# A change to a kernel

A Trainium2 kernel in raw Bass. Each change is traced through the code before it is run; then its result is given, and at the end why.

## The inputs

From the reference program:

~~~python
D_MODEL = 1024
BATCH = 1
SEQ = 256
DEPTH = 1
PLE_DIM = 256
D_POOL = 512
POOL_WINDOWS = (2, 4, 8, 16)
N_POOL_GROUPS = len(POOL_WINDOWS)
POOL_GROUP = D_POOL // N_POOL_GROUPS
D_ATTN = D_MODEL - D_POOL
N_HEADS = 8
HEAD_DIM = D_ATTN // N_HEADS
MOBA_BLOCK = 256
MOBA_TOPK = 3
Q_CHUNK = 32
NUM_BUCKETS = 32
MAX_DISTANCE = 128
D_FF = 2816
CONV_WIDTH = 3
EPS = 1e-6
D_IN = D_POOL + 3 * D_ATTN
DEPTH_2 = 2
N_MEM = 256
N_MIXERS = 3
HEAD_DIM_2 = 64
MIX_HEADS = 12
MIX_WIDTH = MIX_HEADS * HEAD_DIM_2
XA_HEADS = 4
XA_WIDTH = XA_HEADS * HEAD_DIM_2
OUT_IN = MIX_WIDTH + XA_WIDTH
ROPE_THETA = 500000.0
ROT_DIM = HEAD_DIM_2 // 4
LN_EPS = 1e-5
RMS_EPS = 1e-6
DEEPNORM_ALPHA = (2.0 * DEPTH_2) ** 0.25
DEEPNORM_BETA = (8.0 * DEPTH_2) ** -0.25
NSA_KV_HEADS = 4
NSA_GROUP = MIX_HEADS // NSA_KV_HEADS
NSA_KV_WIDTH = NSA_KV_HEADS * HEAD_DIM_2
CMP_LEN = 32
CMP_STRIDE = 16
CMP_HIDDEN = 128
SEL_BLOCK = 64
SEL_TOPK = 16
WINDOW = 512
NSA_QBLOCK = 32
MLA_Q_RANK = 256
def setup_inputs(seed=0):
    out = dict(first_inputs(seed))
    for name, value in second_inputs(seed + 1).items():
        if name != "x":
            out[name + "_2"] = value
    return out
def setup_inputs(seed=0):
    import zlib
    import numpy as np
    out = dict(_drawn_inputs(seed))
    spreads = {}
    factors = {'conv_b': 3.584,
     'nsa_cmp_pe_2': 6.227,
     'mla_q_norm_2': 8.0,
     'mla_kv_norm_2': 8.0,
     'moe_b_grp_2': 6.314,
     'moe_b_exp_2': 8.0}
    for name, (base, spread) in spreads.items():
        noise = np.random.default_rng([zlib.crc32(name.encode()), seed]).standard_normal(out[name].shape)
        drawn = base * np.exp(spread * noise) if base else spread * noise
        out[name] = __import__('jax').numpy.asarray(drawn.astype(out[name].dtype))
    for name, factor in factors.items():
        out[name] = (out[name] * factor).astype(out[name].dtype)
    return out
~~~

## The kernel

This version passes the check below. Parts that the changes do not touch are left out, as marked.

~~~python
from contextlib import ExitStack
import numpy as np
import concourse.bass as bass
from concourse import mybir
F32 = mybir.dt.float32
F32R = mybir.dt.float32r
I32 = mybir.dt.int32
ALU = mybir.AluOpType
ACT = mybir.ActivationFunctionType
AX = mybir.AxisListType
T, D = 256, 1024
KC = 8
# ... lines 13 to 28 left out
def constants():
    ident = np.eye(128, dtype=np.float32)
# ... lines 31 to 61 left out
C_ID, C_MASK, C_COK, C_INV, C_CNT, C_RANK, C_UP, C_ONE, C_IOTA = 0, 128, 384, 414, 438, 502, 506, 634, 762
C_TWO = C_IOTA + CAP
C_ALL = C_TWO + CAP
BLOCKS = [("g", 0), ("u", 0)]
# ... lines 66 to 68 left out
NHALF = 15
class Banks:
    def __init__(self, psum, full, evac):
        self.psum, self.full_sem, self.evac_sem = psum, full, evac
        self.fills, self.drains, self.at, self.turn, self.size = [0] * 8, [0] * 8, {}, 0, {}
        self.turn_side = 0
    def plan(self, stage, n, banks, own=True):
        self.size[stage] = n
        for i in range(n):
            b = banks[i % len(banks)]
            self.at[stage, i] = (b, self.fills[b], self.drains[b])
            self.fills[b] += own
            self.drains[b] += 1
    def work(self, stage, n, own=True):
        self.plan(stage, n, [(self.turn + i) % 4 for i in range(4)], own)
        self.turn = (self.turn + n) % 4
    def side(self, stage, n):
        self.plan(stage, n, [4 + (self.turn_side + i) % 4 for i in range(4)])
        self.turn_side = (self.turn_side + n) % 4
    def ap(self, stage, i):
        return self.psum[self.at[stage, i][0]]
# ... lines 90 to 92 left out
    def full(self, stage, i):
        b, f, _ = self.at[stage, i]
        return self.full_sem[b], f + 1
    def sem_full(self, stage, i):
        return self.full_sem[self.at[stage, i][0]]
    def sem_empty(self, stage, i):
        return self.evac_sem[self.at[stage, i][0]]
    def empty(self, stage, i):
        b, _, d = self.at[stage, i]
        return self.evac_sem[b], d + 1
    def all_empty(self, stage):
        last = {}
        for i in range(self.size[stage]):
            last[self.at[stage, i][0]] = self.empty(stage, i)
        return list(last.values())
# ... lines 108 to 119 left out
def build(nc, ins, out, const, onehot, scratch):
    ctx = ExitStack()
    with ctx:
        def sb(name, shape, dt=F32):
            return ctx.enter_context(nc.sbuf_tensor(name, shape, dt))
        def sem(name):
            return ctx.enter_context(nc.semaphore(name))
# ... lines 127 to 151 left out
        s_msq, s_mnorm, s_mrope, s_qr, s_kp = (sem(f"s_{n}") for n in ("msq", "mnorm", "mrope", "qr", "kp"))
# ... lines 153 to 157 left out
        psum = [ctx.enter_context(nc.psum_tensor(f"ps{i}", [128, 512], F32)) for i in range(8)]
        B = Banks(psum, [sem(f"s_full{i}") for i in range(8)], [sem(f"s_evac{i}") for i in range(8)])
# ... lines 160 to 168 left out
            hTr, yTr = (same.enter_context(nc.sbuf_tensor(n, [128, KC, T], F32R)) for n in ("hTr", "yTr"))
        hT = sb("hT", [128, KC, T])
# ... lines 171 to 173 left out
        colv = sb("colv", [128, 112])
# ... lines 175 to 187 left out
        ident = cst[:, C_ID:C_ID + 128]
# ... lines 189 to 201 left out
        PSC, QN, KN, CW, CB, NROWS = 16, 20, 22, 23, 89, 111
# ... lines 203 to 246 left out
        pm = ar(2 * 672).rearrange("p (t n) -> p t n", t=2)
        cqT = ar(2 * T).rearrange("p (c t) -> p c t", c=2)
        ckT = ar(T).rearrange("p (c t) -> p c t", c=1)
        xqT2 = ar(2 * T).rearrange("p (c t) -> p c t", c=2)
        hf_ = hT[:, :, :].rearrange("p c t -> p (c t)")
        qks = [[a.rearrange("p (t h d) -> p t h d", t=2, h=4) for a in (ar(768), hf_[:, k * 768:k * 768 + 768])]
               for k in range(2)]
        trq = [ar(64).rearrange("p (h d) -> p h d", h=4) for _ in range(4)]
        vm = ar(2 * 768).rearrange("p (t h d) -> p t h d", t=2, h=12)
        qT3 = ar(12 * T).rearrange("p (h t) -> p h t", h=12)
        kT3 = ar(12 * T).rearrange("p (h t) -> p h t", h=12)
# ... lines 258 to 272 left out
        gmax, gs, m1, m2, rk = (sm(2) for _ in range(5))
# ... lines 274 to 348 left out
        def slot_of(name):
            return slots[name_of[name] % 3]
# ... lines 351 to 353 left out
        def first_piece(name):
            return units[name_of[name]]["pieces"][0]
        def used(p, c):
            return s_pc, 2 * p + 1 + c
# ... lines 358 to 374 left out
        for stage in ("rows", "rb", "pe"):
            B.side(stage, 1)
        for stage in ("q", "k", "v"):
# ... lines 378 to 389 left out
        for stage, n in (("mk1", 1), ("h2a", 2), ("mv1", 2), ("h2b", 2)):
# ... lines 391 to 399 left out
        for stage, n in (("kc", 6), ("ks", 3), ("ch0", 1), ("ch1", 1), ("qt", 3), ("cc0", 1), ("cc1", 1), ("kt", 1), ("cs", 2),
                         ("kw", 3), ("xq", 1), ("pt", 6)):
            B.side(stage, n)
        attention_tiles(1, 32, 8)
        B.work("oa", 4, own=False)
        def moe_tiles(i):
            for t in range(2):
                B.work(f"xr{i}{t}", 2)
                B.work(f"lg{i}{t}", 1)
            B.work(f"lt{i}", 1)
            B.work(f"ct{i}", 1)
            settled[f"moe{i}"] = list(B.drains)
            B.plan(f"mo{i}", 4, [4, 5, 6, 7], own=False)
# ... lines 413 to 427 stand in the diff
            jobs = []
            for p in range(heads // 2):
                for t in range(2):
                    for half in range(2):
                        j = make(2 * p + half, t)
                        j.update(t=t, half=half, pair=p0 + p)
# ... lines 434 to 443 left out
        def nsa(h, t):
            mk, w = msk(t)
            r, c, kv = 64 * (h % 2), h // 2, h // 3
            q = qT2[r:r + 64, c, t * 128:t * 128 + 128]
            return dict(
                S=[(q, ksT[r:r + 64, kv + 1 - h % 2, 0:w], w, mk),
# ... lines 450 to 454 left out
        def mla(h, t):
            mk, w = msk(t)
# ... lines 457 to 464 left out
        attn = [pair_jobs(8, moba), pair_jobs(12, nsa) + pair_jobs(4, cross(0, xqT), 6),
                pair_jobs(12, mla) + pair_jobs(4, cross(1, xqT2), 6)]
        tiles, count = [0], 0
        for jobs in attn:
            for j in jobs:
                j.update(J=count, q0=tiles[-1], todo=[(q, s) for q, sp in enumerate(j["S"]) for s in range(sp[2] // 128)])
                tiles.append(tiles[-1] + len(j["S"]))
# ... lines 472 to 474 left out
        def prob(J):
            return units_p[J // 2 % 4][:, J % 2 * 512:J % 2 * 512 + 512]
        def unit_probs(u0, nq, w):
# ... lines 478 to 483 stand in the diff
            def consumed(name):
                if name in stage_of:
                    return B.full(*stage_of[name])
                return s_cut, units[name_of[name]]["pieces"][1]
            names = list(name_of)
            def load(name, wait=True):
# ... lines 490 to 492 left out
                for dst, src in units[u]["parts"]:
                    e.dma_start(dst(slots[u % 3]), src).then_inc(s_w[u % 3], 16)
# ... lines 495 to 532 left out
            e.wait_ge(*B.full("h2a", 1))
            e.wait_ge(*B.full("h2b", 1))
# ... lines 535 to 537 left out
            def expert_half(i, n):
                src = half_source(i, n)
                c = src.shape[1]
                dst = halves[n % NHALF].rearrange("p (c n) -> p c n", c=c)
                e.dma_start(dst, src).then_inc(s_wh[n % NHALF], 16)
            def expert_loads(i, held, after):
# ... lines 544 to 568 left out
                with e.Else():
                    for n in range(NHALF, 96):
                        kind, p = BLOCKS[(n - NHALF) // 4]
# ... lines 572 to 588 left out
        def tensor_program(e):
            def claim(stage, i):
                sem_, n = B.free(stage, i)
                if n:
                    e.wait_ge(sem_, n)
                return B.ap(stage, i)
            def await_empty(*stages):
                for stage in stages:
                    for sem_, n in B.all_empty(stage):
                        e.wait_ge(sem_, n)
# ... lines 599 to 605 left out
            def turn_cols(stage, src, c0, chunks, step=128):
                for c in range(0, chunks, 2):
                    bk = claim(stage, c // 2)
                    m = min(2, chunks - c)
                    for q in range(2 * m):
                        cc = c0 + (c + q // 2) * step
                        ins_ = e.transpose(bk[:, q * 128:q * 128 + 128], src[:, q % 2, cc:cc + 128], ident)
                    ins_.then_inc(B.sem_full(stage, c // 2))
# ... lines 614 to 633 left out
            def memory_beside(i, step):
# ... lines 635 to 644 left out
                if step == 3:
                    ins_.then_inc(B.sem_full("kv0", i))
# ... lines 647 to 650 left out
            def cut(p):
                e.wait_ge(s_cut, p + 1)
                return [a[:, 0:piece[p][2]] for a in pieces[p % 4]]
# ... lines 654 to 680 left out
            def out_proj(stage, pair, p0):
                tok3(stage, 0, pair, 512, p0)
                bks = [claim(stage, 2 + t) for t in range(2)]
                for t in range(2):
                    for j in range(4):
                        pc = cut(p0 + 4 + j)
                        for q in range(2):
# ... lines 688 to 698 stand in the diff
                        if u >= 2:
                            old = jobs[2 * u - 3]
                            if old["S"][0][3] is None:
# ... lines 702 to 711 stand in the diff
                        for i in (2 * u - 6, 2 * u - 5):
                            j = jobs[i]
                            bk = claim(f"t{a}", i)
                            e.wait_ge(s_nm, j["J"] + 1)
                            for o, (q, s) in enumerate(j["todo"]):
# ... lines 717 to 722 stand in the diff
                        memory_beside(1, u - 5)
                    if u >= 4:
                        two = jobs[2 * u - 8:2 * u - 6]
                        t = two[0]["t"]
                        if t == 0:
                            claim(f"o{a}", two[0]["pair"])
                        if a == 1 and u == 4:
                            await_empty("pt")
                        ob = B.ap(f"o{a}", two[0]["pair"])
                        for i in (2 * u - 8, 2 * u - 7):
                            e.wait_ge(*B.empty(f"t{a}", i))
                        mm = [[(j["v"][q][s], Tr[j["J"] % 4][:, o * 128:o * 128 + 128]) for o, (q, s) in enumerate(j["todo"])]
# ... lines 735 to 745 left out
            await_empty("h1")
# ... lines 747 to 750 left out
            e.transpose(bk[:, 0:NROWS], rows[0:NROWS, :], ident[0:NROWS, 0:NROWS]).then_inc(B.sem_full("rows", 0))
            bk = claim("rb", 0)
            e.wait_ge(s_relx, 1)
            e.matmul(bk[0:8, 0:384], relx[0:33, :], oh[0:33, :], start=True, stop=True).then_inc(B.sem_full("rb", 0))
            bk = claim("pe", 0)
            e.transpose(bk[:, 0:32], pes[0:32, :], ident[0:32, 0:32]).then_inc(B.sem_full("pe", 0))
# ... lines 757 to 762 left out
            await_empty("memT")
            attention(0)
            e.wait_ge(s_small, 16 * 11)
            for g in range(4):
                bk = claim("mix", g)
                e.wait_ge(s_mix, g + 1)
                e.matmul(bk[:, 0:256], wpool[:, g, :], uT[:, g, :], start=True, stop=True).then_inc(B.sem_full("mix", g))
            await_empty("o0", "mix")
# ... lines 771 to 825 left out
            for kv in range(2):
                for c in range(0, 5, 2):
# ... lines 828 to 830 left out
                    for q in range(2 * m):
                        c0 = 704 + kv * 256 + (c + q // 2) * 64
# ... lines 833 to 932 left out
            def few_tokens(i, s):
# ... lines 934 to 943 left out
                def project(kind, p, bank):
                    for ab in range(2):
                        e.wait_ge(s["xb" if ab else "xa"], p + 1)
                        for ee in range(2):
                            e.wait_ge(*half_loaded(i, half_number(kind, p, ee, ab)))
                        for c in range(4):
                            for ee in range(2):
                                k = 4 * ab + c
                                o = k * 128 + ee * 64
                                ins_ = e.matmul(bank[64 * ee:64 * ee + 64, :], xgs[p % 2][:, o:o + 64],
                                                half_view(kind, p, ee, ab)[:, c, :], start=(k == 0), stop=(k == 7))
                        ins_.then_inc(s["wf"])
# ... lines 956 to 1012 left out
            def many_tokens(i, s):
# ... lines 1014 to 1030 left out
                for ex in range(16):
                    p, ee = ex // 2, ex % 2
                    for kind in "gu":
                        for ab in range(2):
                            e.wait_ge(*half_loaded(i, half_number(kind, p, ee, ab)))
# ... lines 1036 to 1056 left out
            e.wait_ge(s_join, 4)
            for t in range(2):
                e.wait_ge(s_x[t], 5)
                turn_row("x4", 2 * t, t, x)
# ... lines 1061 to 1068 stand in the diff
                ins_ = e.transpose(bk[:, q * 128:q * 128 + 128], pm[:, q % 2, (q // 2) * 128:(q // 2) * 128 + 128], ident)
            ins_.then_inc(B.sem_full("cq", 0))
            bk = claim("ck", 0)
# ... lines 1072 to 1114 stand in the diff
            experts(1)
        def vector_program(e):
            own, root, hi, job_tile = Own(s_dve), Tally(), Tally(), Tally()
            def settle():
                e.wait_ge(s_dve, own.n)
            def evac(stage, i, dst, src, scale=None, full=None):
                e.wait_ge(*(full or B.full(stage, i)))
                if scale is None:
                    e.tensor_copy(dst, src).then_inc(B.sem_empty(stage, i))
                else:
                    e.tensor_scalar(dst, src, scale, None, ALU.mult).then_inc(B.sem_empty(stage, i))
            def low(stage, i, dst, src, high, scale=None):
                e.wait_ge(s_hi, hi.next())
                if scale is None:
                    e.tensor_tensor(dst, src, high.bitcast(F32), ALU.subtract).then_inc(B.sem_empty(stage, i))
                else:
                    e.scalar_tensor_tensor(dst, src, scale, high.bitcast(F32), ALU.mult,
                                           ALU.subtract).then_inc(B.sem_empty(stage, i))
            def cut(p0, p1):
                for p in range(p0, p1):
                    u, j, m = piece[p]
                    phi, plo = pieces[p % 4]
                    e.wait_ge(s_cast, p + 1)
                    e.tensor_tensor(plo[:, 0:m], slots[u % 3][:, j * m:j * m + m], phi[:, 0:m].bitcast(F32),
                                    ALU.subtract).then_inc(s_cut)
            def inverse_root(dst, src, eps, scale):
                e.tensor_scalar(dst, src, scale, eps, ALU.mult, ALU.add).then_inc(s_var)
# ... lines 1142 to 1162 left out
            def add_stats(stage, i, t, hf, full):
                half = slice(hf * 512, hf * 512 + 512)
                e.wait_ge(*full)
                e.scalar_tensor_tensor(z[:, t, half], x[:, t, half], ALPHA, B.ap(stage, i)[:, :],
                                       ALU.mult, ALU.add).then_inc(B.sem_empty(stage, i))
                e.wait_ge(*B.empty(stage, i))
# ... lines 1169 to 1184 left out
            def rope(x1, x2, k, lo, hi_, heads, tmp, p=128):
                n = hi_ - lo
                c, s = trig[0:p, 0, k, lo:hi_], trig[0:p, 1, k, lo:hi_]
                for _ in heads:
                    c, s = c.unsqueeze(1), s.unsqueeze(1)
                c, s = c.broadcast_to([p, *heads, n]), s.broadcast_to([p, *heads, n])
                settle()
                e.tensor_tensor(tmp[0], x1, c, ALU.mult)
                e.tensor_tensor(tmp[1], x2, s, ALU.mult)
                e.tensor_tensor(tmp[2], x1, s, ALU.mult)
                own.step(e.tensor_tensor(tmp[3], x2, c, ALU.mult))
# ... lines 1196 to 1201 stand in the diff
                for u in range(n + 5):
                    if u < n:
                        ms = unit_stats(jobs[2 * u]["J"] // 2)
                        for i in (2 * u, 2 * u + 1):
                            j = jobs[i]
                            J, nq = j["J"], len(j["S"])
# ... lines 1208 to 1214 stand in the diff
                                    e.tensor_tensor_reduce(L[:, c], b[:, c], mk, 1.0, 3.0e38, ALU.add, ALU.min,
                                                           ms[:, 0, m:m + 1]).then_inc(s_mx)
                                else:
                                    e.tensor_reduce(ms[:, 0, m:m + 1], b[:, c], AX.X, ALU.min).then_inc(s_mx)
                    if 1 <= u <= n:
                        two = jobs[2 * u - 2:2 * u]
                        nq = len(two[0]["S"])
                        ms = unit_stats(two[0]["J"] // 2)
                        e.wait_ge(s_ex, tiles[two[1]["J"] + 1])
                        gates = two[0].get("gates")
                        if gates is None:
                            e.reciprocal(ms[:, 2, 0:2 * nq], ms[:, 1, 0:2 * nq]).then_inc(s_rc)
                        else:
                            own.step(e.reciprocal(ms[:, 2, 0:2 * nq], ms[:, 1, 0:2 * nq]))
# ... lines 1229 to 1234 stand in the diff
                        e.wait_ge(*B.full(f"t{a}", i))
                        if J >= 4:
                            e.wait_ge(s_pv, J - 3)
                        e.tensor_copy(Tr[J % 4][:, 0:w], B.ap(f"t{a}", i)[:, 0:w]).then_inc(B.sem_empty(f"t{a}", i))
# ... lines 1239 to 1357 left out
            for o in range(4):
                t, hf = o // 2, o % 2
                half = slice(hf * 512, hf * 512 + 512)
# ... lines 1361 to 1374 left out
            def rope_heads(t, b0, heads):
                hh = pj[:, t, b0:b0 + heads * 64].rearrange("p (h d) -> p h d", h=heads)
# ... lines 1377 to 1459 left out
            def mixed(stage, gain_loads, p0, ahead):
                cut(p0 + ahead, p0 + 8)
                for t in range(2):
                    add_stats(stage, t, t, 0, used(p0 + 3, t))
                for t in range(2):
                    add_stats(stage, 2 + t, t, 1, (s_pc, 2 * p0 + (16 if t else 9)))
                    layer_norm(t, gain_loads)
# ... lines 1467 to 1542 left out
            def few_tokens(i, s):
# ... lines 1544 to 1550 left out
                def keep(p):
# ... lines 1552 to 1554 left out
                    e.tensor_copy(xgs[p % 2][:, 512:1024], psum[3][:, :]).then_inc(s["xb"])
                def keep_down(p):
# ... lines 1557 to 1559 left out
                    e.tensor_copy(yes[p % 2][:, 512:1024], psum[3][:, :]).then_inc(s["y1"])
# ... lines 1561 to 1563 left out
                for p in range(8):
# ... lines 1565 to 1568 left out
                    e.tensor_tensor(Lb[p % 2][:, :], Lb[p % 2][:, :], psum[1][:, :], ALU.mult).then_inc(s["hm"])
                    if p == 0:
                        for b in (2, 3):
                            e.wait_ge(s["wb"], b + 1)
                            e.tensor_copy((Tb[1], Tb[2])[b - 2][:, :], psum[4 + b][:, :]).then_inc(s["bb"])
# ... lines 1574 to 1576 left out
            def many_tokens(i, s):
                e.wait_ge(s["gh"], 1)
                e.tensor_copy(gT[0:16, :], psum[0][0:16, 0:256]).then_inc(s["mo"])
                for n in range(64):
                    e.wait_ge(s["ua"], n + 1)
                    tm = tms[n % 3]
                    e.tensor_tensor(tm, tm, psum[1 + n % 3][:, 256:512], ALU.mult).then_inc(s["uv"])
            experts(0)
            p0 = first_piece("m0")
            cut(p0, p0 + 2)
# ... lines 1587 to 1596 stand in the diff
                root.next()
            e.wait_ge(s_rstd, root.n)
            for t in range(2):
                for n, (c0, w) in enumerate(((0, 256), (256, 128))):
                    e.tensor_scalar(pm[:, t, c0:c0 + w], pm[:, t, c0:c0 + w], rsm[:, n, t:t + 1], None,
                                    ALU.mult).then_inc(s_mnorm)
            tr = [a[:, 0:16] for a in tmp4]
# ... lines 1604 to 1641 stand in the diff
            def settle():
                e.wait_ge(s_act, own.n)
            def evac(stage, i, dst, src, scale=None, full=None):
                e.wait_ge(*(full or B.full(stage, i)))
                if scale is None:
                    e.copy(dst, src).then_inc(B.sem_empty(stage, i))
                else:
                    e.mul(dst, src, scale).then_inc(B.sem_empty(stage, i))
            def high(stage, i, dst, src, scale=None, full=None):
                e.wait_ge(*(full or B.full(stage, i)))
                if scale is None:
                    e.copy(dst, src).then_inc(s_hi)
                else:
                    e.mul(dst, src, scale).then_inc(s_hi)
# ... lines 1656 to 1659 left out
            def cast(p0, p1):
                for p in range(p0, p1):
                    u, j, m = piece[p]
                    if p == 0:
                        e.wait_ge(s_first, 16)
                    elif j == (0 if u else 2):
                        e.wait_ge(s_w[u % 3], 16 * units[u]["parts_so_far"])
                    if p >= 4:
                        e.wait_ge(s_pc, 2 * (p - 4) + 2)
                    e.copy(pieces[p % 4][0][:, 0:m], slots[u % 3][:, j * m:j * m + m]).then_inc(s_cast)
            def row_squares(t):
                e.activation(z[:, t, :], x[:, t, :], ACT.Square, accum_out=sq[:, t:t + 1]).then_inc(s_sq)
            def half_squares(stage, i, t, hf):
                n = squares.next()
                e.wait_ge(*B.empty(stage, i))
                if n > 1:
# ... lines 1676 to 1681 stand in the diff
                for u in range(n + 5):
                    if u < n:
                        ms = unit_stats(jobs[2 * u]["J"] // 2)
                        for i in (2 * u, 2 * u + 1):
                            j = jobs[i]
                            J, nq = j["J"], len(j["S"])
                            P = prob(J)
                            if u >= 4:
                                e.wait_ge(*B.full(f"t{a}", i - 8))
# ... lines 1691 to 1702 stand in the diff
                        e.wait_ge(*B.full(f"t{a}", i))
                        if J >= 4:
                            e.wait_ge(s_pv, J - 3)
                        e.copy(Tr[J % 4][:, 0:w], B.ap(f"t{a}", i)[:, 0:w]).then_inc(B.sem_empty(f"t{a}", i))
                    if 4 <= u <= n + 3 and jobs[2 * u - 7]["t"]:
                        p = jobs[2 * u - 7]["pair"]
                        high(f"o{a}", p, yTr[:, out_dst + p, :], B.ap(f"o{a}", p)[:, 0:256], None,
                             (s_pv, jobs[2 * u - 7]["J"] + 1))
# ... lines 1711 to 1732 left out
            e.wait_ge(*B.empty("rows", 0))
# ... lines 1734 to 1845 left out
            def experts(i):
# ... lines 1847 to 1861 left out
                with e.Else():
                    many_tokens(i, s)
                    e.drain()
                    e.sem_inc(s_join, 1)
                e.wait_ge(s_join, 4 * i + 4)
            def few_tokens(i, s):
                def keep(p):
# ... lines 1869 to 1871 left out
                    e.copy(xgs[p % 2][:, 0:512], psum[2][:, :]).then_inc(s["xa"])
                def keep_down(p):
# ... lines 1874 to 1876 left out
                    e.copy(yes[p % 2][:, 0:512], psum[2][:, :]).then_inc(s["y0"])
                keep(0)
                for p in range(8):
# ... lines 1880 to 1882 left out
                    e.activation(Lb[p % 2][:, :], psum[0][:, :], ACT.Silu).then_inc(s["sl"])
                    if p:
                        keep_down(p - 1)
                    else:
                        for b in range(2):
                            e.wait_ge(s["wb"], b + 1)
                            e.copy((Pb[2], Tb[0])[b][:, :], psum[4 + b][:, :]).then_inc(s["ba"])
# ... lines 1890 to 1894 left out
                    e.copy(Pb[p % 2][:, :], psum[1][:, :]).then_inc(s["ht"])
                keep_down(7)
            def many_tokens(i, s):
                for ex in range(16):
# ... lines 1899 to 1901 left out
                    e.copy(gbcs[ex % 2], psum[0][:, 0:256]).then_inc(s["y0"])
                    for f in range(4):
# ... lines 1904 to 1907 left out
                        e.activation(tms[n % 3], psum[1 + n % 3][:, 0:256], ACT.Silu).then_inc(s["ua"])
            experts(0)
            p0 = first_piece("m0")
            cast(p0, p0 + 2)
# ... lines 1912 to 1956 stand in the diff
            def gain(i, row):
                e.dma_start(gains[i][:, :], row.partition_broadcast(128)).then_inc(s_g[i], 16)
            def inverse_root(dst):
# ... lines 1960 to 1968 stand in the diff
                    P = unit_probs(U, nq, w)
                    e.drain()
                    e.tensor_tensor(P, P, unit_stats(U)[:, 2, 0:2 * nq].unsqueeze(2).broadcast_to([128, 2 * nq, w]),
                                    ALU.mult).then_inc(s_nm, 2)
            e.drain()
# ... lines 1974 to 1977 left out
            e.drain()
            e.memset(relx[32:33, :], 1.0).then_inc(s_relx)
            e.wait_ge(*B.empty("rb", 0))
            e.dma_start(scratch, rb[0:8, :].unsqueeze(1).broadcast_to([8, 16, 384])).then_inc(s_bias, 16)
# ... lines 1982 to 1985 left out
            for sem_, n in B.all_empty("u"):
                e.wait_ge(sem_, n)
            for g in range(4):
                src = uT[:, g, :]
                for k in range(g + 1):
                    sh = 1 << k
                    dst = (pA, pB)[k % 2]
                    e.drain()
                    e.tensor_copy(dst[:, 0:sh], src[:, 0:sh])
                    e.drain()
                    e.tensor_tensor(dst[:, sh:T], src[:, sh:T], src[:, 0:T - sh], ALU.add)
                    src = dst
                e.drain()
                e.tensor_tensor(src[:, 0:16], src[:, 0:16], cst[:, C_CNT + g * 16:C_CNT + g * 16 + 16], ALU.mult)
                e.drain()
                e.tensor_scalar(src[:, 16:T], src[:, 16:T], 0.5 ** (g + 1), None, ALU.mult)
                e.drain()
# ... lines 2003 to 2013 left out
            for j in range(NJ):
                e.wait_ge(s_h2h, j + 1)
                e.drain()
# ... lines 2017 to 2028 left out
            for hf in range(2):
                half = slice(hf * 512, hf * 512 + 512)
# ... lines 2031 to 2043 left out
            e.drain()
            e.memset(kcB, 0.0).then_inc(s_kcz)
            for a in (0, 320):
                e.drain()
                e.memset(kcp[:, a:a + 64], 0.0).then_inc(s_kcz)
            e.drain()
# ... lines 2050 to 2060 left out
            def experts(i):
# ... lines 2062 to 2064 left out
                with e.If(n <= CAP):
                    e.wait_ge(s["pl"], 2)
                    e.wait_ge(s_gate, i + 1)
                    for t in range(2):
                        e.drain()
# ... lines 2070 to 2072 left out
                    e.drain()
                    e.sem_inc(s_join, 1)
                with e.Else():
                    for n64 in range(64):
# ... lines 2077 to 2081 left out
                        e.drain()
                        e.tensor_tensor(yes[ex % 2][:, f * 256:f * 256 + 256], tms[n64 % 3], gbcs[ex % 2],
                                        ALU.mult).then_inc(s["pl"])
                    e.drain()
# ... lines 2086 to 2088 left out
                    inverse_root(rstd[:, t:t + 1])
                    if t == 0:
                        add_shift(4 + 2 * i, 2 + 2 * i)
            experts(0)
# ... lines 2093 to 2105 stand in the diff
            for t in range(2):
                inverse_root(rstd[:, t:t + 1])
                if t == 0:
                    add_shift(5, 3)
# ... lines 2110 to 2143 left out
        return nc.dram_tensor(name, a.shape, _mybir.dt.from_np(a.dtype), kind="ExternalInput").ap()
# ... lines 2145 to 2153 left out
~~~

## The check

Each version is built for the chip and then run in the instruction-level simulator with its race detector on. The run must end, and the outputs must be finite and agree with the reference within bounds. A version can fail by a data race, a semaphore race, a deadlock, NaN or inf, wrong values, a read of memory that it has not written, or a refusal by the build. The simulator fills memory that was never written with NaN and refuses most reads of bytes that still belong to an earlier tile.

## Change 1, to the kernel above

~~~diff
--- before.py
+++ after.py
@@ -413,15 +413,14 @@
         moe_tiles(0)
         B.work("x4", 4)
         B.work("m", 4, own=False)
-        for stage, n in (("xq2", 1), ("cq", 1), ("ck", 1)):
-            B.work(stage, n)
-        for n in range(6):
-            B.work(f"mp{n}", 2)
-            if n >= 2:
-                B.work(f"mt{n - 2}", 2)
-        for n in (4, 5):
-            B.work(f"mt{n}", 2)
+        for stage, n in (("cq", 1), ("ck", 1)):
+            B.side(stage, n)
+        for stage in ("mp0", "mp1", "mp2", "mp3", "mt0", "mt1"):
+            B.work(stage, 2)
         attention_tiles(2, 32, 8)
+        for stage in ("mt2", "mt3", "mp4", "mp5", "mt4", "mt5"):
+            B.plan(stage, 2, [2, 3])
+        B.plan("xq2", 1, [2])
         B.work("ob", 4, own=False)
         moe_tiles(1)
         def pair_jobs(heads, make, p0=0):
@@ -478,6 +477,10 @@
             return units_p[u0 % 4][:, :].rearrange("p (m s) -> p m s", m=2 * nq)[:, :, 0:w]
         def unit_stats(u0):
             return mrs[u0 % 4]
+        def scores(a, u, half):
+            if a == 2 and u < 12:
+                return psum[u % 2][:, half * 256:half * 256 + 256]
+            return psum[2 * (u % 2) + half]
         def sync_program(e):
             stage_of = {"mk0": ("kv0", 0), "mv0": ("kv0", 1), "mk1": ("mk1", 0), "mv1": ("mv1", 1), "ple": ("ple", 3),
                         "cmp": ("ch1", 0), "uq": ("mp4", 1), "ukv": ("mp5", 1)}
@@ -688,11 +691,54 @@
                             ins_ = three(bks[t][:, :], [a[:, 2 * j + q, t * 128:t * 128 + 128] for a in pair],
                                          [a[:, q * 512:q * 512 + 512] for a in pc], j == 0 and q == 0, j == 3 and q == 1)
                     ins_.then_inc(s_pc, 7 if t else 1)
+            wq_ = slot_of("uq")[:, 0:2304].rearrange("p (c n) -> p c n", c=2)
+            wk_ = slot_of("ukv")[:, 0:1536]
+            def project(n):
+                part, kind = n // 2, n % 2
+                for t in range(2):
+                    bk = claim(f"mp{n}", t)
+                    if kind == 0:
+                        for k in range(2):
+                            ins_ = e.matmul(bk[:, 0:384], cqT[:, k, t * 128:t * 128 + 128],
+                                            wq_[:, k, part * 384:part * 384 + 384], start=(k == 0), stop=(k == 1))
+                    else:
+                        ins_ = e.matmul(bk[:, :], ckT[:, 0, t * 128:t * 128 + 128], wk_[:, part * 512:part * 512 + 512],
+                                        start=True, stop=True)
+                    ins_.then_inc(B.sem_full(f"mp{n}", t))
+            def turn_heads(n):
+                part, kind = n // 2, n % 2
+                src = qks[kind][part % 2]
+                if kind == 0:
+                    e.wait_ge(s_qr, 2 * part + 2)
+                else:
+                    await_empty(f"mp{n}")
+                    e.wait_ge(s_kp, 2 * part + 2)
+                for hh in range(2):
+                    bk = claim(f"mt{n}", hh)
+                    for q in range(4):
+                        h, t = 2 * hh + q // 2, q % 2
+                        ins_ = e.transpose(bk[0:96, q * 128:q * 128 + 128], src[:, t, h, :], ident)
+                    ins_.then_inc(B.sem_full(f"mt{n}", hh))
             def attention(a):
                 jobs = attn[a]
                 n = len(jobs) // 2
                 for b in range(4):
                     e.wait_ge(B.evac_sem[b], settled[a][b])
+                def beside(u):
+                    if u == 1:
+                        turn_heads(2)
+                    elif u == 2:
+                        turn_heads(3)
+                    elif u == 3:
+                        project(4)
+                    elif u == 4:
+                        project(5)
+                    elif u == 5:
+                        turn_heads(4)
+                    elif u == 6:
+                        turn_heads(5)
+                    elif u == 7:
+                        turn_cols("xq2", pm, 416, 2)
                 for u in range(n + 4):
                     if u < n:
                         two = jobs[2 * u:2 * u + 2]
@@ -702,10 +748,16 @@
                                 e.wait_ge(s_ex, tiles[old["J"] + 1])
                             else:
                                 e.wait_ge(s_mx, tiles[old["J"] + 1])
+                        if a == 2 and u == 4:
+                            await_empty("mt2", "mt3")
+                        if a == 2 and u == 8:
+                            await_empty("mt4", "mt5")
+                        if a == 2 and u == 12:
+                            await_empty("xq2")
                         for q in range(len(two[0]["S"])):
                             for j in two:
                                 lq, kk, w, mk = j["S"][q]
-                                ins_ = e.matmul(psum[2 * (u % 2) + j["half"]][:, q * 256:q * 256 + w], lq, kk,
+                                ins_ = e.matmul(scores(a, u, j["half"])[:, q * 256:q * 256 + w], lq, kk,
                                                 start=True, stop=True)
                         ins_.then_inc(s_s, 2)
                     if 3 <= u <= n + 2:
@@ -717,6 +769,8 @@
                                 c = q * 256 + s * 128
                                 ins_ = e.transpose(bk[:, o * 128:o * 128 + 128], prob(j["J"])[:, c:c + 128], ident)
                             ins_.then_inc(B.sem_full(f"t{a}", i))
+                    if a == 2:
+                        beside(u)
                     if a == 0 and u < 4:
                         memory_beside(0, u)
                     if a == 0 and 5 <= u < 9:
@@ -1061,8 +1115,6 @@
             await_empty("x4")
             tok3("m", 0, h1, 512, first_piece("m0"))
             tok3("m", 2, h1, 160, first_piece("m1"))
-            await_empty("m")
-            turn_cols("xq2", pm, 416, 2)
             bk = claim("cq", 0)
             e.wait_ge(s_mnorm, 4)
             for q in range(4):
@@ -1072,43 +1124,15 @@
             for q in range(2):
                 ins_ = e.transpose(bk[:, q * 128:q * 128 + 128], pm[:, q, 256:384], ident)
             ins_.then_inc(B.sem_full("ck", 0))
-            wq_ = slot_of("uq")[:, 0:2304].rearrange("p (c n) -> p c n", c=2)
-            wk_ = slot_of("ukv")[:, 0:1536]
-            def project(n):
-                part, kind = n // 2, n % 2
-                for t in range(2):
-                    bk = claim(f"mp{n}", t)
-                    if kind == 0:
-                        for k in range(2):
-                            ins_ = e.matmul(bk[:, 0:384], cqT[:, k, t * 128:t * 128 + 128],
-                                            wq_[:, k, part * 384:part * 384 + 384], start=(k == 0), stop=(k == 1))
-                    else:
-                        ins_ = e.matmul(bk[:, :], ckT[:, 0, t * 128:t * 128 + 128], wk_[:, part * 512:part * 512 + 512],
-                                        start=True, stop=True)
-                    ins_.then_inc(B.sem_full(f"mp{n}", t))
-            def turn_heads(n):
-                part, kind = n // 2, n % 2
-                src = qks[kind][part % 2]
-                if kind == 0:
-                    e.wait_ge(s_qr, 2 * part + 2)
-                else:
-                    await_empty(f"mp{n}")
-                    e.wait_ge(s_kp, 2 * part + 2)
-                for hh in range(2):
-                    bk = claim(f"mt{n}", hh)
-                    for q in range(4):
-                        h, t = 2 * hh + q // 2, q % 2
-                        ins_ = e.transpose(bk[0:96, q * 128:q * 128 + 128], src[:, t, h, :], ident)
-                    ins_.then_inc(B.sem_full(f"mt{n}", hh))
             e.wait_ge(*loaded("uq"))
             e.wait_ge(*loaded("ukv"))
             await_empty("cq", "ck")
-            for n in range(6):
+            for n in range(4):
                 project(n)
-                if n >= 2:
-                    turn_heads(n - 2)
-            turn_heads(4)
-            turn_heads(5)
+            for n in range(2):
+                turn_heads(n)
+            for i in (2, 3):
+                e.wait_ge(*B.empty("m", i))
             attention(2)
             await_empty("o2")
             out_proj("ob", (yTr, hTr), first_piece("ob0"))
@@ -1196,6 +1220,37 @@
                 settle()
                 own.step(e.tensor_tensor(x1, tmp[0], tmp[1], ALU.subtract))
                 return e.tensor_tensor(x2, tmp[2], tmp[3], ALU.add)
+            def second_queries(part):
+                if part == 2:
+                    e.wait_ge(*B.full("mt0", 1))
+                n = 2 * part
+                evac(f"mp{n}", 1, qks[0][part % 2][:, 1, :, :],
+                     B.ap(f"mp{n}", 1)[:, 0:384].rearrange("p (h d) -> p h d", h=4))
+            def rope_queries(part):
+                qk = qks[0][part % 2]
+                for t in range(2):
+                    e.wait_ge(*B.empty(f"mp{2 * part}", t))
+                    rope(qk[:, t, :, 64:80], qk[:, t, :, 80:96], t, 8, 24, [4], trq).then_inc(s_qr)
+                    e.wait_ge(s_qr, 2 * part + t + 1)
+            def turned_heads(n):
+                part, kind = n // 2, n % 2
+                dst, h0 = (qT3, kT3)[kind], 4 * part + 2
+                evac(f"mt{n}", 1, dst[0:96, h0:h0 + 2, :], B.ap(f"mt{n}", 1)[0:96, :].rearrange("p (h t) -> p h t", h=2),
+                     None if kind else -float(96.0 ** -0.5))
+            def latent_beside(u):
+                if u == 0:
+                    rope_queries(1)
+                elif u == 1:
+                    turned_heads(2)
+                elif u == 2:
+                    turned_heads(3)
+                elif u == 3:
+                    second_queries(2)
+                    rope_queries(2)
+                elif u == 5:
+                    turned_heads(4)
+                elif u == 6:
+                    turned_heads(5)
             def attention(a, out_dst):
                 jobs = attn[a]
                 n = len(jobs) // 2
@@ -1208,7 +1263,7 @@
                             e.wait_ge(s_s, J + 1)
                             if u >= 4:
                                 e.wait_ge(*B.full(f"t{a}", i - 8))
-                            b, L = psum[2 * (u % 2) + j["half"]], prob(J)
+                            b, L = scores(a, u, j["half"]), prob(J)
                             for q, (lq, kk, w, mk) in enumerate(j["S"]):
                                 c, m = slice(q * 256, q * 256 + w), j["half"] * nq + q
                                 if mk is not None:
@@ -1229,6 +1284,8 @@
                             settle()
                             r4 = ms[:, 2, :].rearrange("p (h q) -> p h q", h=2)
                             e.tensor_tensor(r4, r4, gates, ALU.mult).then_inc(s_rc)
+                    if a == 2:
+                        latent_beside(u)
                     if 3 <= u <= n + 2:
                         i = 2 * u - 5
                         J, w = jobs[i]["J"], 128 * len(jobs[i]["todo"])
@@ -1587,10 +1644,9 @@
             for t in range(2):
                 turned_low("x4", 2 * t, t, (hTr, yTr))
             cut(p0 + 2, p0 + 4)
-            for n, (c0, w) in enumerate(((0, 512), (512, 160))):
-                p0 = first_piece(f"m{n}")
-                cut(p0 + 4, p0 + 8)
-                evac("m", 2 * n + 1, pm[:, 1, c0:c0 + w], B.ap("m", 2 * n + 1)[:, 0:w], None, used(p0 + 3, 1))
+            p0 = first_piece("m0")
+            cut(p0 + 4, p0 + 8)
+            evac("m", 1, pm[:, 1, 0:512], B.ap("m", 1)[:, 0:512], None, used(p0 + 3, 1))
             e.wait_ge(s_msq, 4)
             for n, w in enumerate((256, 128)):
                 e.tensor_scalar(rsm[:, n, :], sqm[:, n, :], 1.0 / w, 1e-6, ALU.mult, ALU.add).then_inc(s_var)
@@ -1604,38 +1660,21 @@
             for t in range(2):
                 rope(pm[:, t, 384:400], pm[:, t, 400:416], t, 8, 24, [], tr).then_inc(s_mrope)
                 e.wait_ge(s_mrope, t + 1)
+            p0 = first_piece("m1")
+            cut(p0 + 4, p0 + 6)
+            evac("m", 3, pm[:, 1, 512:672], B.ap("m", 3)[:, 0:160], None, used(p0 + 3, 1))
             e.wait_ge(*B.full("cq", 0))
             for c in range(2):
                 ins_ = e.tensor_scalar(cqT[:, c, :], B.ap("cq", 0)[:, c * 256:c * 256 + 256], colv[:, QN + c:QN + c + 1],
                                        None, ALU.mult)
             ins_.then_inc(B.sem_empty("cq", 0))
-            evac("ck", 0, ckT[:, 0, :], B.ap("ck", 0)[:, 0:256], colv[:, KN:KN + 1])
-            def project(n):
-                part, kind = n // 2, n % 2
-                if kind:
-                    return
-                qk = qks[0][part % 2]
-                if part == 2:
-                    e.wait_ge(*B.full("mt0", 1))
-                evac(f"mp{n}", 1, qk[:, 1, :, :], B.ap(f"mp{n}", 1)[:, 0:384].rearrange("p (h d) -> p h d", h=4))
-                for t in range(2):
-                    e.wait_ge(*B.empty(f"mp{n}", t))
-                    ins_ = rope(qk[:, t, :, 64:80], qk[:, t, :, 80:96], t, 8, 24, [4], trq)
-                    ins_.then_inc(s_qr)
-                    e.wait_ge(s_qr, 2 * part + t + 1)
-            def turned_heads(n):
-                part, kind = n // 2, n % 2
-                dst, h0 = (qT3, kT3)[kind], 4 * part + 2
-                evac(f"mt{n}", 1, dst[0:96, h0:h0 + 2, :], B.ap(f"mt{n}", 1)[0:96, :].rearrange("p (h t) -> p h t", h=2),
-                     None if kind else -float(96.0 ** -0.5))
-            for n in range(6):
-                project(n)
-                if n >= 2:
-                    turned_heads(n - 2)
-            turned_heads(4)
-            turned_heads(5)
+            second_queries(0)
+            rope_queries(0)
+            second_queries(1)
+            turned_heads(0)
+            turned_heads(1)
             attention(2, 0)
-            mixed("ob", 5, first_piece("ob0"), 4)
+            mixed("ob", 5, first_piece("ob0"), 2)
             experts(1)
         def scalar_program(e):
             own, squares = Own(s_act), Tally()
@@ -1676,6 +1715,41 @@
                     e.wait_ge(s_ssq, n - 1)
                 e.activation(Lb[0][:, :], z[:, t, hf * 512:hf * 512 + 512], ACT.Square,
                              accum_out=ss4[:, t, hf:hf + 1]).then_inc(s_ssq)
+            def first_queries(part):
+                if part == 2:
+                    e.wait_ge(*B.full("mt0", 1))
+                n = 2 * part
+                evac(f"mp{n}", 0, qks[0][part % 2][:, 0, :, :],
+                     B.ap(f"mp{n}", 0)[:, 0:384].rearrange("p (h d) -> p h d", h=4))
+            def keys_and_values(part):
+                if part == 2:
+                    e.wait_ge(*B.full("mt1", 1))
+                n = 2 * part + 1
+                for t in range(2):
+                    e.wait_ge(*B.full(f"mp{n}", t))
+                    b4 = B.ap(f"mp{n}", t)[:, :].rearrange("p (h d) -> p h d", h=4)
+                    e.copy(qks[1][part % 2][:, t, :, 0:64], b4[:, :, 0:64])
+                    e.copy(vm[:, t, 4 * part:4 * part + 4, :], b4[:, :, 64:128]).then_inc(B.sem_empty(f"mp{n}", t))
+            def turned_heads(n):
+                part, kind = n // 2, n % 2
+                dst, h0 = (qT3, kT3)[kind], 4 * part
+                evac(f"mt{n}", 0, dst[0:96, h0:h0 + 2, :], B.ap(f"mt{n}", 0)[0:96, :].rearrange("p (h t) -> p h t", h=2),
+                     None if kind else -float(96.0 ** -0.5))
+            def latent_beside(u):
+                if u == 1:
+                    turned_heads(2)
+                elif u == 2:
+                    turned_heads(3)
+                elif u == 3:
+                    first_queries(2)
+                elif u == 4:
+                    keys_and_values(2)
+                elif u == 5:
+                    turned_heads(4)
+                elif u == 6:
+                    turned_heads(5)
+                elif u == 7:
+                    evac("xq2", 0, xqT2, B.ap("xq2", 0)[:, :].rearrange("p (c t) -> p c t", c=2), -0.125)
             def attention(a, out_dst):
                 jobs = attn[a]
                 n = len(jobs) // 2
@@ -1691,12 +1765,14 @@
                             for q, (lq, kk, w, mk) in enumerate(j["S"]):
                                 c, m = slice(q * 256, q * 256 + w), j["half"] * nq + q
                                 e.wait_ge(s_mx, j["q0"] + q + 1)
-                                src = psum[2 * (u % 2) + j["half"]] if mk is None else P
+                                src = scores(a, u, j["half"]) if mk is None else P
                                 e.activation(P[:, c], src[:, c], ACT.Exp, bias=ms[:, 0, m:m + 1], scale=-1.0,
                                              accum_out=ms[:, 1, m:m + 1]).then_inc(s_ex)
                     if a == 0 and u in (4, 9):
                         i = u // 9
                         evac("kv0", i, (mv if i else mkT)[:, 0, :, :], B.ap("kv0", i)[:, :].rearrange("p (c t) -> p c t", c=2))
+                    if a == 2:
+                        latent_beside(u)
                     if 3 <= u <= n + 2:
                         i = 2 * u - 6
                         J, w = jobs[i]["J"], 128 * len(jobs[i]["todo"])
@@ -1912,45 +1988,29 @@
             for t in range(2):
                 turned_high("x4", 2 * t, t, hTr)
             cast(p0 + 2, p0 + 4)
-            for n, (c0, w) in enumerate(((0, 512), (512, 160))):
-                p0 = first_piece(f"m{n}")
-                cast(p0 + 4, p0 + 8)
-                evac("m", 2 * n, pm[:, 0, c0:c0 + w], B.ap("m", 2 * n)[:, 0:w], None, used(p0 + 3, 0))
-            for sem_, n in B.all_empty("m"):
-                e.wait_ge(sem_, n)
+            p0 = first_piece("m0")
+            cast(p0 + 4, p0 + 8)
+            evac("m", 0, pm[:, 0, 0:512], B.ap("m", 0)[:, 0:512], None, used(p0 + 3, 0))
+            for i in range(2):
+                e.wait_ge(*B.empty("m", i))
             for t in range(2):
                 for n, (c0, w) in enumerate(((0, 256), (256, 128))):
                     if t or n:
                         e.wait_ge(s_msq, 2 * t + n)
                     e.activation(Lb[0][:, 0:w], pm[:, t, c0:c0 + w], ACT.Square, accum_out=sqm[:, n, t:t + 1]).then_inc(s_msq)
-            evac("xq2", 0, xqT2, B.ap("xq2", 0)[:, :].rearrange("p (c t) -> p c t", c=2), -0.125)
-            def project(n):
-                part, kind = n // 2, n % 2
-                qk = qks[kind][part % 2]
-                if part == 2:
-                    e.wait_ge(*B.full(f"mt{n - 4}", 1))
-                if kind == 0:
-                    evac(f"mp{n}", 0, qk[:, 0, :, :], B.ap(f"mp{n}", 0)[:, 0:384].rearrange("p (h d) -> p h d", h=4))
-                    return
-                for t in range(2):
-                    e.wait_ge(*B.full(f"mp{n}", t))
-                    b4 = B.ap(f"mp{n}", t)[:, :].rearrange("p (h d) -> p h d", h=4)
-                    e.copy(qk[:, t, :, 0:64], b4[:, :, 0:64])
-                    e.copy(vm[:, t, 4 * part:4 * part + 4, :], b4[:, :, 64:128]).then_inc(B.sem_empty(f"mp{n}", t))
-            def turned_heads(n):
-                part, kind = n // 2, n % 2
-                dst, h0 = (qT3, kT3)[kind], 4 * part
-                evac(f"mt{n}", 0, dst[0:96, h0:h0 + 2, :], B.ap(f"mt{n}", 0)[0:96, :].rearrange("p (h t) -> p h t", h=2),
-                     None if kind else -float(96.0 ** -0.5))
-            for n in range(6):
-                project(n)
-                if n >= 2:
-                    turned_heads(n - 2)
-            turned_heads(4)
-            turned_heads(5)
+            p0 = first_piece("m1")
+            cast(p0 + 4, p0 + 6)
+            evac("m", 2, pm[:, 0, 512:672], B.ap("m", 2)[:, 0:160], None, used(p0 + 3, 0))
+            evac("ck", 0, ckT[:, 0, :], B.ap("ck", 0)[:, 0:256], colv[:, KN:KN + 1])
+            first_queries(0)
+            keys_and_values(0)
+            first_queries(1)
+            keys_and_values(1)
+            turned_heads(0)
+            turned_heads(1)
             attention(2, 0)
             p0 = first_piece("ob0")
-            cast(p0 + 4, p0 + 8)
+            cast(p0 + 2, p0 + 8)
             experts(1)
         def pool_program(e):
             root = Tally()
@@ -1960,9 +2020,18 @@
                 e.wait_ge(s_var, root.next())
                 e.drain()
                 e.tensor_tensor(dst, dst, half_pow[:, 0:dst.shape[-1]], ALU.pow).then_inc(s_rstd)
+            def rope_keys(part):
+                for t in range(2):
+                    if part == 2:
+                        e.wait_ge(*B.full("mt1", 1))
+                    e.drain()
+                    e.tensor_copy(qks[1][part % 2][:, t, :, 64:96],
+                                  pm[:, t, 384:416].unsqueeze(1).broadcast_to([128, 4, 32])).then_inc(s_kp)
             def attention(a):
                 jobs = attn[a]
                 for u in range(len(jobs) // 2):
+                    if a == 2 and u == 2:
+                        rope_keys(2)
                     j = jobs[2 * u]
                     U, nq, w = j["J"] // 2, len(j["S"]), j["S"][0][2]
                     e.wait_ge(s_rc, U + 1)
@@ -2093,13 +2162,8 @@
             for n in range(2):
                 inverse_root(rsm[:, n, :])
             e.wait_ge(s_mrope, 2)
-            for part in range(3):
-                for t in range(2):
-                    if part == 2:
-                        e.wait_ge(*B.full("mt1", 1))
-                    e.drain()
-                    e.tensor_copy(qks[1][part % 2][:, t, :, 64:96],
-                                  pm[:, t, 384:416].unsqueeze(1).broadcast_to([128, 4, 32])).then_inc(s_kp)
+            for part in range(2):
+                rope_keys(part)
             attention(2)
             e.wait_ge(s_pv, 80)
             norm_gains(1, 0)
~~~

### Trace

**Step 1. The hunks.**
- Planning: `cq`, `ck` move to banks 4–7; mp0–3, mt0, mt1 use rotating banks 0–3; mt2, mt3, mp4, mp5, mt4, mt5, xq2 are planned on banks 2 and 3 after `attention_tiles(2, 32, 8)`.
- `scores(a, u, half)`: for `a == 2 and u < 12`, both halves share bank `u % 2`; otherwise bank `2 * (u % 2) + half`.
- Tensor: `project`, `turn_heads` move up; `beside(u)` runs them in attention; new `await_empty` at u = 4, 8, 12.
- Tensor tail: xq2's early turn goes, four projections and two head turns precede attention, and a wait on m 2 and 3 is added.
- Vector: `second_queries`, `rope_queries`, `turned_heads`, `latent_beside`; m 3 evacuated later; `mixed(..., 2)`.
- - Scalar: the matching first halves, `ck` now evacuated here, casts split 2 and 6.
- Pool: `rope_keys(part)`; part 2 at u = 2 of attention 2.

**Step 2. Planned order against issue order on banks 2 and 3.** The plan is mt2, mt3, mp4, mp5, mt4, mt5, xq2. `beside` issues mt2 (u=1), mt3 (2), mp4 (3), mp5 (4), mt4 (5), mt5 (6), xq2 (7). The orders agree, so each `claim` waits on the drain just before it. Tile 0 is on bank 2 and tile 1 on bank 3. Scalar drains bank 2 throughout; bank 3 is drained by Vector, except mp5, where Scalar drains both. Each tile is filled only after the previous drain, so counts on `evac_sem[3]` stay serial.

**Step 3. Do heads arrive before the scores read them?** `pair_jobs` makes unit u = 2·pair + t. Units 0–3 use heads 0–3, 4–7 use heads 4–7, 8–11 use heads 8–11, 12–15 the cross heads. Part 0 is turned by mt0, mt1, whose drains belong to the stages planned before attention. At u=4 `await_empty("mt2", "mt3")` covers part 1; at u=8 `await_empty("mt4", "mt5")` covers part 2; at u=12 `await_empty("xq2")` covers `xqT2`. The values `vm` of part 2 come from `keys_and_values(2)`, and `turn_heads(5)` has `await_empty(f"mp{n}")` for mp5 long before unit 8's product at u=12. The operands are ordered.

**Step 4. Does the interleaving deadlock?** Tensor u=1 issues scores, then `turn_heads(2)` waits `s_qr >= 4`; Vector's `rope_queries(1)` sits at u=0 and needs only unit 0's scores. Tensor u=3 issues `project(4)` after scores 3 and after transposing unit 0, which needs `s_rc` from Vector u=1. Vector u=3 then waits for mp4, already reachable. Scalar u=4 waits for mp5, issued at tensor u=4 after mp4 drained, which Scalar and Vector do at u=3. `turn_heads(4)` needs `s_qr >= 6`, given at Vector u=3. `turn_heads(5)` needs `s_kp >= 6`; Pool gives it at u=2, after `s_rc` of unit 1 and mt1. No cycle appears.

**Step 5. Buffer reuse in the latent projections.** Part 2 reuses `qks[kind][0]`. Both query writers wait `B.full("mt0", 1)`; key writers on Scalar and Pool wait `B.full("mt1", 1)`. Tensor completes matmuls in program order, so the last transpose of part 0 covers the earlier one. `rope_queries` waits both mp drains before it changes columns 64–96. These reuses close.

**Step 6. `pm` and the casts.** xq2 reads `pm` columns 416–671, written by m 2 and m 3; tensor waits `B.empty("m", i)` for i in 2, 3 before attention. Casting `m1+4 .. m1+6` and then `ob0+2 .. ob0+8` leaves no gap if ob0 begins at m1+4, which the former ranges (m1+4..+8, then ob0+4..+8) agree with. The lines defining the pieces are left out. `ck` on Scalar takes `colv[:, KN:KN + 1]` as scale; the Trainium skill's ScalarE page allows a per-partition `[128,1]` scale.

**Step 7. Two halves in one bank.** For u < 12 each unit puts its halves at columns 0–255 and 256–511. A second `start=True` clears bits of the bank, not data, and each product here is a single start-and-stop matmul, so the first half survives. Could Vector and Scalar then read one bank together? Scalar reads `scores` only `if mk is None`; `mla` takes `mk, w = msk(t)`, and with a mask Scalar reads `P`. `msk` itself is left out, but masked MLA jobs leave Vector as the only reader.

**Step 8. Score bank reuse within u < 12.** At u, the old job is `jobs[2 * u - 3]`, second job of unit u−2. u=2: bank 0, waits unit 0. u=7: bank 1, waits unit 5, which held bank 1. u=11: bank 1, waits unit 9, which held bank 1. The two-unit distance matches the two-bank rotation.

**Step 9. The change of layout at u=12.** `scores(2, 12, 0)` is bank 0 and `scores(2, 12, 1)` is bank 1. Unit 10 held bank 0, unit 11 held bank 1, both halves. The wait at u=12 is on `old = jobs[21]`, second job of unit 10: `e.wait_ge(s_mx, tiles[old["J"] + 1])`. It says nothing of unit 11, whose scores in bank 1 Vector reads with `tensor_tensor_reduce(L[:, c], b[:, c], ...)`. Does another wait cover unit 11?
- `await_empty("xq2")` is met by Scalar's u=7 work, before unit 11.
- At tensor u=11, the transposes take jobs 16 and 17 (unit 8) and wait `s_nm` for unit 8, which needs Vector's `s_rc` at u=9.
- The product at u=11 is unit 7; its `B.empty` for t tiles 14 and 15 needs Vector and Scalar only through u=10.
- `claim` of o is skipped there, since unit 7 has t = 1; the t claims concern earlier tiles.

So Vector need have reached only the end of u=10, while tensor issues unit 12 half 1 over bank 1. The write and unit 11's read are unordered, in the same bytes and the same bank. The Trainium skill's PSUM page says a TensorE write against a VectorE access of one bank and quadrant is a collision with no arbitration.

**Step 10. The next units.** u=13 uses banks 2 and 3, last used by mt5 and xq2, both awaited, and its wait covers unit 11; u=14 waits unit 12. Only the transition is open.

**Step 11. Weighing.** The steps before 9 found no earlier fault. The missing order at u=12 exists on every schedule, as no chain of waits links unit 11's reads to the write into `psum[1]`. Wrong values could follow from the overwrite, but a race detector should meet the unordered pair first. The forecast is a data race on PSUM bank 1 between tensor's unit 12 scores and Vector's reading of unit 11.

Verdict before the run: it fails with a data race (chance of passing: 5 in 100).

### Result

The version failed with a data race.

~~~text
RaceCondition: Single-core race (core 0)
WRITE(hT) without proper synchronization with prior op READ(hTr) which is PE instruction #3564, but this WRITE is only synchronized with PE instructions through #3547.
Prior Instruction I-6795 :  PE Matmult out=[dt.float32@ps0_set:[[512, 128], [1, 160]]] in=[dt.float32r@plo0_set+160:[[1024, 128], [1, 160]], dt.float32r@hTr_set+768:[[2048, 128], [1, 128]]] start_tensor_calc=False stop_tensor_calc=False tile_size=(128, 128) tile_position=(0, 0) 
Current Instruction I-14342 :  PL TensorCopy out=[dt.float32@hT_set+832:[[2048, 128], [96, 4], [1, 32]]] in=[dt.float32@arena_set+384:[[12360, 128], [0, 4], [1, 32]]]  update:S[s_kp]++1
~~~

## Trying a fix

The message's WRITE is I-14342, Pool's `tensor_copy` at `hT_set+832`. Since `qks[1][1]` starts at 768 of `hf_`, 832 is `rope_keys(1)`, t = 0, columns 64 on. The prior READ is PE #3564, a 160-wide matmul, so `tok3("m", 2, h1, 160, ...)`; Pool is ordered only through PE #3547. Before the change Vector evacuated m 3, behind `used(p0 + 3, 1)`, ahead of the ropes, so `s_mrope >= 2` covered every read of `hTr`. Now m 3 follows the ropes, and the moved `evac("m", 3, ...)` line is part of what opened the gap. Pool must wait for the last use of m1's fourth piece. The wait belongs before `rope_keys(1)` only, because part 0 lies in the arena; Vector's early ropes stay. A missing ordering wait stands at u = 12 too: `jobs[21]` covers unit 10, while `psum[1]` still holds unit 11. That needs unit 11's `s_mx` count.

~~~diff
--- before.py
+++ after.py
@@ -755,4 +755,5 @@
                         if a == 2 and u == 12:
                             await_empty("xq2")
+                            e.wait_ge(s_mx, tiles[jobs[23]["J"] + 1])
                         for q in range(len(two[0]["S"])):
                             for j in two:
@@ -2163,6 +2164,7 @@
                 inverse_root(rsm[:, n, :])
             e.wait_ge(s_mrope, 2)
-            for part in range(2):
-                rope_keys(part)
+            rope_keys(0)
+            e.wait_ge(*used(first_piece("m1") + 3, 1))
+            rope_keys(1)
             attention(2)
             e.wait_ge(s_pv, 80)
~~~

`s_pc` reaches the awaited count only when tensor has finished m1, so Pool's write follows all reads of `hTr`. Those matmuls need only casts and cuts that precede the ropes, so no cycle forms. At u = 12 tensor now waits for Vector's unit 11, which needs scores and transposes issued by u = 11. The remaining risk is a further reuse hazard in left-out lines, such as arena aliases or piece tables, hidden so far by this first stop. Chance of passing: 77 in 100.

The patched version passed the check.

The run confirms that both waits together pass; the patched version was not run on a chip. It cures the key write. The wait at u = 12 closes the gap of step 9, but no run tested that hunk alone. "need only casts and cuts" is too narrow: the matmuls also follow `await_empty("x4")`, likewise met before the ropes. Given up is, among other things, an earlier issue of unit 12's half 0, which needs only unit 10; the overlap of part 1's key write with m1's matmul #3564 was the race itself.

## Why change 1 failed

The deciding rule is that a wait on another engine's semaphore orders earlier accesses only if they lie on the chain behind its count. Before the change more than one chain protected the key write, among them Vector's evacuation of m 3 ahead of the ropes, and Scalar's `B.all_empty("m")` ahead of its squares, carried on by `s_msq`. Both of these were cut.

The message shows the rule at work: Pool was ordered behind PE only through #3547, and the read is #3564. That `hTr` and `hT` share bytes is shown by the message; the lines that place them are left out in part. The Trainium skill's overview calls unsynchronised access to the same memory by independent engines a real hazard. A chip could give wrong `m` values; not run.

The trace in hindsight. The trace forecast the right kind of failure by another cause: it blamed PSUM bank 1, and the run stopped at Pool's write into `hT`. Step 5 closed "These reuses close" after looking at part 2 alone; it never asked where `qks[1][1]` lies. Step 10's "Only the transition is open" holds for the score banks but is false for the whole change; the part 1 key write was open too. Step 11's forecast of a race on PSUM bank 1 is not what the run reported; it stopped at the `hT` pair.

The fault of step 9 holds on recount: unit 12 writes bank 1 while no wait covers unit 11's reads. No run shows it. The patched version closes it with a wait on `s_mx` through `jobs[23]`, the second job of unit 11.

Step 6 is false in part: of the columns 416–671 that xq2 reads, 416–511 are written by m 0 and m 1 (`pm[:, 0, 0:512]` and `pm[:, 1, 0:512]`), and only 512–671 by m 2 and m 3; the tensor engine's wait on `s_mnorm` before `cq` orders the former. Steps 6 and 7 leaned on left-out lines.

To carry over. When a wait is narrowed or moved, list every later access, on any engine, that relied on it directly or through a chain of semaphores, and resolve each view to its bytes, aliases included.
